# Four staging buffers for the first layer's relative-position words, with the pooling buffer's zero fill moved behind the bias build

A Trainium2 kernel in raw Bass, reviewed for correctness before it was run.

## The reference

~~~python
import jax, jax.numpy as jnp
from jax import lax
import numpy as np
D_MODEL = 1024
BATCH = 1
SEQ = 256
DEPTH = 2
D_MIX = D_MODEL
D_POOL = D_MIX // 2
POOL_WINDOWS = (2, 4, 8, 16)
N_POOL_GROUPS = len(POOL_WINDOWS)
POOL_GROUP_DIM = D_POOL // N_POOL_GROUPS
D_ATTN = D_MIX - D_POOL
NA_HEAD_DIM = 32
NA_HEADS = D_ATTN // NA_HEAD_DIM
D_IN = D_POOL + 3 * D_ATTN
GRID_W = 64
NA_KH_MAX = 8
NA_KW = 16
D_FF = 4 * D_MODEL
N_EXPERTS = 8
TOP_K = 2
D_FF_EXPERT = (7 * D_MODEL) // 2
MOE_BLOCK = 256
RMS_EPS = 1e-6
N_DENSE = (DEPTH + 1) // 2
N_MOE = DEPTH // 2
kernel_name = 'hybrid_pool_natten_moe_encoder'
def rmsnorm(x, g):
    xf = x.astype(jnp.float32)
    y = xf * lax.rsqrt(jnp.mean(xf * xf, axis=-1, keepdims=True) + RMS_EPS)
    return (y * g.astype(jnp.float32)).astype(x.dtype)
def pool_mixer(u, pool_w, pool_scale):
    S = u.shape[1]
    uf = u.astype(jnp.float32)
    cs = jnp.concatenate([jnp.zeros_like(uf[:, :1]), jnp.cumsum(uf, axis=1)], axis=1)
    t = np.arange(S)
    outs = []
    for g, w in enumerate(POOL_WINDOWS):
        c_lo, c_hi = g * POOL_GROUP_DIM, (g + 1) * POOL_GROUP_DIM
        lo = np.clip(t - w // 2, 0, S)
        hi = np.clip(t + w - w // 2, 0, S)
        csg = cs[:, :, c_lo:c_hi]
        win_mean = (csg[:, hi] - csg[:, lo]) / (hi - lo).astype(np.float32)[None, :, None]
        delta = (win_mean - uf[:, :, c_lo:c_hi]).astype(u.dtype)
        outs.append(jnp.einsum('bsc,cd->bsd', delta, pool_w[g]))
    return jnp.concatenate(outs, axis=-1) * pool_scale
def neighbourhood_attention(q, k, v, rpb):
    B, S = q.shape[0], q.shape[1]
    rows = S // GRID_W
    kh = min(NA_KH_MAX, rows)
    qg = (q * (NA_HEAD_DIM ** -0.5)).reshape(B, rows, GRID_W, NA_HEADS, NA_HEAD_DIM)
    kg = k.reshape(B, rows, GRID_W, NA_HEADS, NA_HEAD_DIM)
    vg = v.reshape(B, rows, GRID_W, NA_HEADS, NA_HEAD_DIM)
    cols = np.arange(GRID_W)
    c0 = np.clip(cols - NA_KW // 2, 0, GRID_W - NA_KW)
    col_idx = c0[:, None] + np.arange(NA_KW)[None, :]
    dc = col_idx - cols[:, None] + (NA_KW - 1)
    def one_row(r):
        r0 = jnp.clip(r - kh // 2, 0, rows - kh)
        k_rows = lax.dynamic_slice_in_dim(kg, r0, kh, axis=1)
        v_rows = lax.dynamic_slice_in_dim(vg, r0, kh, axis=1)
        k_nb = k_rows[:, :, col_idx]
        v_nb = v_rows[:, :, col_idx]
        q_row = lax.dynamic_index_in_dim(qg, r, axis=1, keepdims=False)
        s = jnp.einsum('bchd,bicjhd->bhcij', q_row, k_nb, preferred_element_type=jnp.float32)
        dr = r0 + jnp.arange(kh) - r + (NA_KH_MAX - 1)
        bias = rpb[:, dr[:, None, None], dc[None, :, :]]
        s = s + jnp.transpose(bias, (0, 2, 1, 3)).astype(jnp.float32)[None]
        p = jax.nn.softmax(s.reshape(B, NA_HEADS, GRID_W, kh * NA_KW), axis=-1)
        p = p.reshape(B, NA_HEADS, GRID_W, kh, NA_KW).astype(v.dtype)
        return jnp.einsum('bhcij,bicjhd->bchd', p, v_nb)
    out = lax.map(one_row, jnp.arange(rows))
    return jnp.transpose(out, (1, 0, 2, 3, 4)).reshape(B, S, D_ATTN)
def swiglu(x, wg, wu, wd):
    a = jnp.einsum('bsd,df->bsf', x, wg)
    b = jnp.einsum('bsd,df->bsf', x, wu)
    return jnp.einsum('bsf,fd->bsd', jax.nn.silu(a) * b, wd)
def moe_swiglu(h, w_router, w_gate, w_up, w_down):
    B, S, D = h.shape
    T = B * S
    xt = h.reshape(T, D)
    logits = jnp.einsum('td,de->te', xt, w_router, preferred_element_type=jnp.float32)
    top_logit, top_idx = lax.top_k(logits, TOP_K)
    gates = jax.nn.softmax(top_logit, axis=-1)
    A = T * TOP_K
    e_flat = top_idx.reshape(A)
    g_flat = gates.reshape(A)
    tok_flat = jnp.repeat(jnp.arange(T, dtype=jnp.int32), TOP_K)
    order = jnp.argsort(e_flat)
    e_sorted = e_flat[order]
    counts = jnp.bincount(e_flat, length=N_EXPERTS)
    padded = (counts + MOE_BLOCK - 1) // MOE_BLOCK * MOE_BLOCK
    start = jnp.cumsum(counts) - counts
    pad_end = jnp.cumsum(padded)
    pad_start = pad_end - padded
    dest = pad_start[e_sorted] + (jnp.arange(A) - start[e_sorted])
    n_blocks = (A + MOE_BLOCK - 1) // MOE_BLOCK + N_EXPERTS
    n_rows = n_blocks * MOE_BLOCK
    row_tok = jnp.zeros((n_rows,), jnp.int32).at[dest].set(tok_flat[order])
    row_gate = jnp.zeros((n_rows,), jnp.float32).at[dest].set(g_flat[order])
    block_expert = jnp.minimum(
        jnp.searchsorted(pad_end, jnp.arange(n_blocks) * MOE_BLOCK, side='right'), N_EXPERTS - 1)
    def run_block(args):
        tok, gate, e = args
        xb = xt[tok]
        a = xb @ w_gate[e]
        b = xb @ w_up[e]
        y = (jax.nn.silu(a) * b) @ w_down[e]
        return y * gate[:, None].astype(y.dtype)
    ys = lax.map(run_block, (row_tok.reshape(n_blocks, MOE_BLOCK),
                             row_gate.reshape(n_blocks, MOE_BLOCK), block_expert))
    out = jnp.zeros((T, D), h.dtype).at[row_tok].add(ys.reshape(n_rows, D).astype(h.dtype))
    return out.reshape(B, S, D)
def setup_inputs(seed: int = 0) -> dict:
    key = jax.random.key(seed)
    ks = jax.random.split(key, 17)
    f32 = jnp.float32
    def nrm(k, shape, scale):
        return jax.random.normal(k, shape, f32) * scale
    def gain(k, shape):
        return 1.0 + 0.05 * jax.random.normal(k, shape, f32)
    return {
        'x': nrm(ks[0], (BATCH, SEQ, D_MODEL), 1.0),
        'mix_norm_pre': gain(ks[1], (DEPTH, D_MODEL)),
        'mix_norm_post': gain(ks[2], (DEPTH, D_MODEL)),
        'ffn_norm_pre': gain(ks[3], (DEPTH, D_MODEL)),
        'ffn_norm_post': gain(ks[4], (DEPTH, D_MODEL)),
        'w_in': nrm(ks[5], (DEPTH, D_MODEL, D_IN), D_MODEL ** -0.5),
        'pool_w': nrm(ks[6], (DEPTH, N_POOL_GROUPS, POOL_GROUP_DIM, POOL_GROUP_DIM), POOL_GROUP_DIM ** -0.5),
        'pool_scale': gain(ks[7], (DEPTH, D_POOL)),
        'na_rpb': nrm(ks[8], (DEPTH, NA_HEADS, 2 * NA_KH_MAX - 1, 2 * NA_KW - 1), 0.1),
        'w_out': nrm(ks[9], (DEPTH, D_MIX, D_MODEL), D_MIX ** -0.5),
        'dense_w_gate': nrm(ks[10], (N_DENSE, D_MODEL, D_FF), D_MODEL ** -0.5),
        'dense_w_up': nrm(ks[11], (N_DENSE, D_MODEL, D_FF), D_MODEL ** -0.5),
        'dense_w_down': nrm(ks[12], (N_DENSE, D_FF, D_MODEL), D_FF ** -0.5),
        'moe_router': nrm(ks[13], (N_MOE, D_MODEL, N_EXPERTS), D_MODEL ** -0.5),
        'moe_w_gate': nrm(ks[14], (N_MOE, N_EXPERTS, D_MODEL, D_FF_EXPERT), D_MODEL ** -0.5),
        'moe_w_up': nrm(ks[15], (N_MOE, N_EXPERTS, D_MODEL, D_FF_EXPERT), D_MODEL ** -0.5),
        'moe_w_down': nrm(ks[16], (N_MOE, N_EXPERTS, D_FF_EXPERT, D_MODEL), D_FF_EXPERT ** -0.5),
    }
def reference(x, mix_norm_pre, mix_norm_post, ffn_norm_pre, ffn_norm_post, w_in, pool_w,
              pool_scale, na_rpb, w_out, dense_w_gate, dense_w_up, dense_w_down,
              moe_router, moe_w_gate, moe_w_up, moe_w_down):
    B, S, _ = x.shape
    h = x
    for layer in range(DEPTH):
        hn = rmsnorm(h, mix_norm_pre[layer])
        proj = jnp.einsum('bsd,de->bse', hn, w_in[layer])
        u = proj[..., :D_POOL]
        q = proj[..., D_POOL:D_POOL + D_ATTN].reshape(B, S, NA_HEADS, NA_HEAD_DIM)
        k = proj[..., D_POOL + D_ATTN:D_POOL + 2 * D_ATTN].reshape(B, S, NA_HEADS, NA_HEAD_DIM)
        v = proj[..., D_POOL + 2 * D_ATTN:].reshape(B, S, NA_HEADS, NA_HEAD_DIM)
        y_pool = pool_mixer(u, pool_w[layer], pool_scale[layer])
        y_na = neighbourhood_attention(q, k, v, na_rpb[layer])
        mix = jnp.einsum('bse,ed->bsd', jnp.concatenate([y_pool, y_na], axis=-1), w_out[layer])
        h = h + rmsnorm(mix, mix_norm_post[layer])
        hn = rmsnorm(h, ffn_norm_pre[layer])
        j = layer // 2
        if layer % 2 == 0:
            f = swiglu(hn, dense_w_gate[j], dense_w_up[j], dense_w_down[j])
        else:
            f = moe_swiglu(hn, moe_router[j], moe_w_gate[j], moe_w_up[j], moe_w_down[j])
        h = h + rmsnorm(f, ffn_norm_post[layer])
    return h
_drawn_inputs = setup_inputs
def setup_inputs(seed=0):
    import zlib
    import numpy as np
    out = dict(_drawn_inputs(seed))
    spreads = {}
    factors = {}
    for name, (base, spread) in spreads.items():
        noise = np.random.default_rng([zlib.crc32(name.encode()), seed]).standard_normal(out[name].shape)
        drawn = base * np.exp(spread * noise) if base else spread * noise
        out[name] = __import__('jax').numpy.asarray(drawn.astype(out[name].dtype))
    for name, factor in factors.items():
        out[name] = (out[name] * factor).astype(out[name].dtype)
    return out
~~~

## The kernel before

This version passed the check below.

Parts that the change does not touch are left out, as marked.

~~~python
from contextlib import ExitStack
import concourse.bass as bass
from concourse import mybir
from concourse.alu_op_type import AluOpType as ALU
ACT = mybir.ActivationFunctionType
AX = mybir.AxisListType
F32 = mybir.dt.float32
F32R = mybir.dt.float32r
I32 = mybir.dt.int32
P = 128
D = 1024
DT = D // P
S = 256
NT = S // P
DEPTH = 2
C4 = 512
C2 = 256
HEADS = 16
HD = 32
ROWS, COLS = 4, 64
QC = 32
WIN = 40
WIN0 = 24
KWIN = 16
RPB_H, RPB_R = 15 * 31, 31
RW = 3 * RPB_H + 3 * RPB_R + (WIN - 1) + 8 + 1
MASKED = -1e30
EPS = 1e-6
POOL_PAD = 8
FE = 3584
DBLOCKS = 4096 // C4
NE = 8
CAP = 96
PAIR = 64
ITEM_CAP = (CAP, PAIR, CAP, CAP, PAIR, CAP, CAP, PAIR)
ITEM_RANK = (0, 5, 1, 2, 6, 3, 4, 7)
TRIPLES = 2
EXTRA = 5
ITEMS = NE + EXTRA
FH = FE // 2
FJ = FH // 4
DJ = D // 4
FT = FH // P
Q = 32
TG = CAP // Q
GROUPS = 8
RING = 3
STAGE = 3
MIX_LOADS = 6
DENSE_LOADS = 3 * DBLOCKS
MOE0 = 2 * MIX_LOADS + DENSE_LOADS
assert 2 * MOE0 % STAGE == 0
UNIT = FE
SLOTS = 8
# ... lines 55 to 59 left out
DENSE = ffn_order(DBLOCKS)
UNITS = 3 * DT
TURNS = UNITS // SLOTS
HALF_UNITS = DT // 2
BANKS = 2 * TG
PARTS = BANKS - 1
assert UNITS % SLOTS == 0 and HALF_UNITS * UNIT == FT * D
K_ID, K_TRI, K_ONE = 0, P, 2 * P
K_IOTA = 3 * P
K_MASK = K_IOTA + P
K_EDGE = K_MASK + 2 * WIN
K_LT = K_EDGE + 64
K_KEY = K_LT + 64
K_RANK = K_KEY + NE
K_EID = K_RANK + NE
K_CAP = K_EID + NE
K_ZERO = K_CAP + NE
K_EPS = K_ZERO + 2
K_ALL = K_EPS + 1
def mixing_first_load(layer):
    return layer * (MIX_LOADS + DENSE_LOADS)
def hybrid_encoder(nc, x, mix_pre, mix_post, ffn_pre, ffn_post, w_in, pool_w, pool_scale, rpb,
                   w_out, d_gate, d_up, d_down, router, e_gate, e_up, e_down, consts, out):
    with ExitStack() as ctx:
        def sem(name):
            return ctx.enter_context(nc.semaphore(name))
        plan_top = [-(-nc.sbuf_base // 32) * 32]
        def sb(name, shape, dt=F32, over=None, skip=0):
            size = 4
            for n in shape[1:]:
                size *= n
            if over is None:
                at = plan_top[0]
                plan_top[0] += -(-size // 32) * 32
            else:
                at = addr[over] + skip
            addr[name] = at
            return nc.alloc_sbuf_tensor_at(name, shape, dt, offset=at)
        addr = {}
        ring = sb("ring", [P, RING, 8 * C4])
# ... lines 100 to 113 left out
        kT = sb("kT", [P, 4, S])
        vv = sb("vv", [P, NT, C4])
        uT = sb("uT", [P, 4, S + 2 * POOL_PAD])
        win_a = sb("win_a", [P, S + 2 * POOL_PAD])
        win_b = sb("win_b", [P, S + 2 * POOL_PAD])
        bias = sb("bias", [P, HEADS * 2 * ROWS * WIN])
        prob = sb("prob", [P, 2, 4, ROWS, COLS])
        pt23 = sb("pt23", [P, 2, D])
        poolw = sb("poolw", [P, 4, P])
        ypT_lo = sb("ypT_lo", [P, 4, S], F32R)
        delta = sb("delta", [P, 4, S])
        negmax = sb("negmax", [P, 2, 4])
        sums = sb("sums", [P, 2, 4])
        rinv = sb("rinv", [P, 2, 4])
        router_hi = sb("router_hi", [P, DT, NE], F32R)
        router_lo = sb("router_lo", [P, DT, NE], F32R)
        rt = sb("rt", [P, 512])
        item_pos = sb("item_pos", [P, NT, ITEMS + 1])
        item_gate = sb("item_gate", [P, NT, ITEMS + 1])
        cur = sb("cur", [P, 3, NT])
        plan = sb("plan", [1, 8], I32)
        order = sb("order", [1, 8], I32)
        assert plan_top[0] <= nc.sbuf_usable_end
        pt01 = sb("pt01", [P, 2, D], over="hs")
        assert 4 * RW <= 4 * 2 * D
        rwords = (sb("rwords_a", [P, RW], over="pt23"),
                  sb("rwords_b", [P, RW], over="ypT_lo"))
        win_c = sb("win_c", [P, S + 2 * POOL_PAD], over="qT")
        win_d = sb("win_d", [P, S + 2 * POOL_PAD], over="qT", skip=2048)
        lgT = sb("lgT", [NE, S], over="win_a")
        ypT_hi = sb("ypT_hi", [P, 4, S], F32R, over="kT")
        yaT_hi = sb("yaT_hi", [P, 4, S], F32R, over="prob")
        yaT_lo = sb("yaT_lo", [P, 4, S], F32R, over="prob", skip=4 * 4 * S)
        dhid_hi = sb("dhid_hi", [P, 4, S], F32R, over="qT")
        dhid_lo = sb("dhid_lo", [P, 4, S], F32R, over="kT")
        dsilu = sb("dsilu", [P, 2, C4], over="vv")
        facc = sb("facc", [P, NT, D], over="prob")
        hid = sb("hid", [P, 2, TG, FJ], over="hT_hi")
        e = hid[:, :, :, :].rearrange("p h s (t r) -> p h s t r", r=Q)
        hidp = sb("hidp", [P, 2, FT, Q], over="hT_hi", skip=4 * 2 * TG * FJ)
        xT = sb("xT", [P, DT, CAP], over="poolw")
        y = sb("y", [P, TG, DJ], over="poolw", skip=4 * DT * CAP)
        pickw = sb("pickw", [P, NT, TG * P], over="poolw", skip=4 * (DT * CAP + TG * DJ))
        pick = sb("pick", [P, NT, CAP], over="poolw", skip=4 * (DT * CAP + TG * DJ + NT * TG * P))
        spread = sb("spread", [P, NT, TG, P], over="w_hi", skip=4 * 3 * UNIT)
        units = [sb("unit0", [P, UNIT], over="bias")]
        units += [sb(f"unit{k}", [P, UNIT], over="ring", skip=4 * 8 * C4 * (k - 1)) for k in range(1, 4)]
        units += [sb(f"unit{k}", [P, UNIT], over="w_hi", skip=4 * UNIT * (k - 4)) for k in range(4, 7)]
        units += [sb("unit7", [P, UNIT], over="qT")]
        ident = cst[:, K_ID:K_ID + P]
        tri = cst[:, K_TRI:K_TRI + P]
# ... lines 165 to 175 left out
        def query_order(ap):
            v = ap.rearrange("p (r b c) -> p r b c", b=2, r=ROWS)
            a = [list(d) for d in v.ap]
            return bass.AP(v.tensor, v.offset + QC - 1, a[:-1] + [[-1, QC]])
        def token_order(ap):
            v = ap.rearrange("p (n c) -> p n c", c=QC)
            a = [list(d) for d in v.ap]
            return bass.AP(v.tensor, v.offset + QC - 1, a[:-1] + [[-1, QC]])
        def pt(k):
            t = pt01 if k < 2 else pt23
            return t[:, k % 2, :].rearrange("p (k m q) -> p k m q", k=2, m=4)
        def columns_half(ap, c):
            return ap.rearrange("p (t n) -> p t n", t=DT)[:, :, c * C2:(c + 1) * C2]
        def halves(seq, rows_first):
            out_ = []
            for c in range(2):
# ... lines 192 to 194 left out
                if rows_first:
                    out_.append((src[:, c * 8 * C2:(c + 1) * 8 * C2], hi, lo))
                else:
                    out_.append((columns_half(src, c), hi.rearrange("p (t n) -> p t n", t=DT),
                                 lo.rearrange("p (t n) -> p t n", t=DT)))
            return out_
        def rows_first(seq):
            j = seq % (MIX_LOADS + DENSE_LOADS)
            return 4 <= j < MIX_LOADS or (j >= MIX_LOADS and DENSE[j - MIX_LOADS][0] == "down")
        pa, pb, pc, pd = (ctx.enter_context(nc.psum_tensor(n, [P, 2 * C4], F32)) for n in ("pa", "pb", "pc", "pd"))
        half_landed = sem("half_landed")
        w_landed = [sem(f"w_landed{i}") for i in range(RING)]
        unit_landed = [sem(f"unit_landed{i}") for i in range(SLOTS)]
        unit_done = sem("unit_done")
        hi_ready = sem("hi_ready")
        split_ready = sem("split_ready")
        half_done = sem("half_done")
        cst_landed = sem("cst_landed")
        x_landed = sem("x_landed")
        rows_landed = sem("rows_landed")
        poolw_landed = sem("poolw_landed")
        gpre_landed = sem("gpre_landed")
        gpost_landed = sem("gpost_landed")
        router_landed = sem("router_landed")
        rwords_landed = [[sem(f"rwords_landed{layer}_{i}") for i in range(2)] for layer in range(DEPTH)]
        bias_part = sem("bias_part")
        cols_tp = sem("cols_tp")
        cols_ready = sem("cols_ready")
        squares = sem("squares")
        rms_pre = sem("rms_pre")
        hs_ready = sem("hs_ready")
        hs_tp = sem("hs_tp")
        hT_hi_ready = sem("hT_hi_ready")
        hT_ready = sem("hT_ready")
        fill_act = sem("fill_act")
        fill_dve = sem("fill_dve")
        qk_done = sem("qk_done")
        scored = sem("scored")
        negmax_ready = sem("negmax_ready")
        exp_done = sem("exp_done")
        prob_ready = sem("prob_ready")
        tp0_done = sem("tp0_done")
        tp1_done = sem("tp1_done")
        pt_dve = sem("pt_dve")
        pt_act = sem("pt_act")
# ... lines 240 to 269 left out
        cur_ready = sem("cur_ready")
        pick_ready = sem("pick_ready")
        pickw_ready = sem("pickw_ready")
        gate_done = sem("gate_done")
        up_done = sem("up_done")
        gather_done = sem("gather_done")
        x_act = sem("x_act")
        x_dve = sem("x_dve")
        spread_tp = sem("spread_tp")
        spread_ready = sem("spread_ready")
        silu_done = sem("silu_done")
        product_done = sem("product_done")
        e_ready = sem("e_ready")
        y_act = sem("y_act")
        y_dve = sem("y_dve")
        comb_done = sem("comb_done")
        facc_done = sem("facc_done")
        out_landed = sem("out_landed")
        def load_rwords(eng, layer, quarter):
            n = 4 * layer + quarter
            first = layer * HEADS * RPB_H + 4 * quarter * RPB_H + 7 * RPB_R + RPB_R // 2 - 8
            if n >= 2:
                eng.wait_ge(bias_part, 2 * (n - 1))
            for r in range(ROWS):
                src = bass.AP(rpb.tensor, first - RPB_R * r - (QC - 1), [[1, QC], [1, RW]])
                eng.dma_start(rwords[n % 2][QC * r:QC * (r + 1), :], src).then_inc(
                    rwords_landed[layer][quarter % 2], 16)
        def window_delta(eng, link, layer, g, bufs):
            w = 2 << g
            src, n = uT[:, g, :], S + 2 * POOL_PAD
            for k in range(g + 1):
                n -= 1 << k
                dst = bufs[k % 2]
                link(eng.tensor_tensor(dst[:, 0:n], src[:, 0:n], src[:, (1 << k):(1 << k) + n], ALU.add))
                src = dst
            at = POOL_PAD - w // 2
            mean = src[:, at:at + S]
            link(eng.tensor_scalar(mean, mean, 1.0 / w, None, ALU.mult))
            ends = bass.AP(src, mean.offset, [list(mean.ap[0]), [S - 8, 2], [1, 8]])
            link(eng.tensor_tensor(ends, ends, edge[:, g], ALU.mult))
            return eng.tensor_tensor(delta[:, g, :], mean, uT[:, g, POOL_PAD:POOL_PAD + S], ALU.subtract)
        MH = 2 * MOE0
        def quad(j):
            return slice(Q * j, Q * (j + 1))
        def bank(half, s):
            return (pa, pb, pc)[s][:, half * C4:half * C4 + FJ]
        def ready_count(i, half, s, groups):
            return i * BANKS + (half * TG + (TG if s == groups - 1 else s + 1))
        def bank_step(s, groups):
            return TG - s if s == groups - 1 else 1
        def bank_count(half, s, groups):
            return half * TG + s + 1 if groups == TG else (1, 3, 5)[2 * half + s]
        def count_step(half, s, groups):
            return 1 if groups == TG or half == s == 0 else 2
        down_out = (pd[:, 0:DJ], pd[:, C4:C4 + DJ], pd[:, DJ:2 * DJ])
        comb_out = (pb[:, 0:C4], pb[:, C4:2 * C4], pc[:, 0:C4], pc[:, C4:2 * C4])
        block = ctx.enter_context(nc.Block())
        @block.sync
        def _(sp):
            sp.dma_start(h[:, :, :], x[0].rearrange("(t p) n -> p t n", p=P)).then_inc(x_landed, 16)
            sp.dma_start(cst[:, :], consts).then_inc(cst_landed, 16)
            def load(seq, src, tiles):
                if seq >= RING:
                    sp.wait_ge(split_ready, 2 * (seq - RING) + 2)
                dst = ring[:, seq % RING, :].rearrange("p (t n) -> p t n", t=tiles)
                if seq == 0:
                    sp.dma_start(dst[:, :, 0:C2], src[:, :, 0:C2]).then_inc(half_landed, 16)
                    dst, src = dst[:, :, C2:C4], src[:, :, C2:C4]
                sp.dma_start(dst, src).then_inc(w_landed[seq % RING], 16)
            def by_tile(w):
                return w.rearrange("(t p) n -> p t n", p=P)
            for layer in range(DEPTH):
                s0 = mixing_first_load(layer)
                wi, wo = by_tile(w_in[layer]), by_tile(w_out[layer])
                for j, c in enumerate((1, 2, 3, 0)):
                    load(s0 + j, wi[:, :, c * C4:(c + 1) * C4], DT)
                    if layer == 0:
                        load_rwords(sp, 0, j)
                load(s0 + 4, wo[:, 4:8, :], 4)
                load(s0 + 5, wo[:, 0:4, :], 4)
                if layer == 0:
                    for j, (what, b) in enumerate(DENSE):
                        cut = slice(b * C4, (b + 1) * C4)
                        if what == "down":
                            load(MIX_LOADS + j, by_tile(d_down[0, cut]), 4)
                        else:
                            w = d_gate if what == "gate" else d_up
                            load(MIX_LOADS + j, by_tile(w[0])[:, :, cut], DT)
            def load_unit(expert, u):
                part, v = u // DT, u % DT
                if part == 2:
                    src = e_down[0, expert].rearrange("e (h p t) n -> p (e h) (t n)", h=2, p=P)
                    at = v % HALF_UNITS * UNIT
                    src = src[:, v // HALF_UNITS, at:at + UNIT]
                else:
                    src = (e_gate, e_up)[part][0, expert].rearrange("e (t p) n -> p (e t) n", p=P)[:, v, :]
                sp.dma_start(units[u % SLOTS][:, :], src).then_inc(unit_landed[u % SLOTS], 16)
            def load_item(i, expert, first=0):
                for u in range(first, UNITS):
                    sp.wait_ge(unit_done, i * UNITS + (u - SLOTS + 1))
                    load_unit(bass.ds(expert, 1), u)
            zeroth = slice(0, 1)
            sp.wait_ge(scored, GROUPS * DEPTH)
            load_unit(zeroth, 0)
            for u in range(1, 4):
                sp.wait_ge(split_ready, 2 * (MOE0 - 3 + u))
                load_unit(zeroth, u)
            sp.wait_ge(half_done, MH)
            for u in range(4, SLOTS):
                load_unit(zeroth, u)
            for u in range(SLOTS, UNITS):
                sp.wait_ge(unit_done, u - SLOTS + 1)
                load_unit(zeroth, u)
            sp.wait_ge(order_ready, 1)
            with sp.Fori(0, TRIPLES) as k:
                for n in range(1, 4):
                    expert = sp.value_load(order[0:1, bass.ds(k * 3 + n, 1)], min_val=0, max_val=NE - 1)
                    load_item(k * 3 + n, expert)
            expert = sp.value_load(order[0:1, NE - 1:NE], min_val=0, max_val=NE - 1)
            load_item(NE - 1, expert)
            sp.wait_ge(plan_ready, 1)
            extra = sp.value_load(plan[0:1, 7:8], min_val=0, max_val=EXTRA)
            with sp.Fori(0, EXTRA) as n:
                with sp.If(n < extra):
                    expert = sp.value_load(plan[0:1, bass.ds(n, 1)], min_val=0, max_val=NE - 1)
                    load_item(n + NE, expert)
            for t in range(NT):
                sp.wait_ge(h_ready, 2 * 3 + t + 1)
                sp.dma_start(out[0, t * P:(t + 1) * P, :], h[:, t, :]).then_inc(out_landed, 16)
            sp.wait_ge(out_landed, 16 * NT)
        @block.gpsimd
        def _(pool):
            steps = [0]
            def link(ins):
                steps[0] += 1
                ins.then_inc(pool_step, 1)
                pool.wait_ge(pool_step, steps[0])
            def load_gpre(n):
                src = (mix_pre if n % 2 == 0 else ffn_pre)[n // 2]
                if n:
                    pool.wait_ge(hs_ready, 2 * n)
                pool.dma_start(gpre[:, :], src.partition_broadcast(P)).then_inc(gpre_landed, 16)
            def load_gpost(n):
                src = (mix_post if n % 2 == 0 else ffn_post)[n // 2]
                if n:
                    pool.wait_ge(h_ready, 2 * n)
                pool.dma_start(gpost[:, :], src.partition_broadcast(P)).then_inc(gpost_landed, 16)
            def build_bias(layer):
                for quarter in range(4):
                    n = 4 * layer + quarter
                    pool.wait_ge(rwords_landed[layer][quarter % 2], 64 * (quarter // 2 + 1))
                    for b in range(2):
                        at = rwords[n % 2][:, 8 - 8 * b:]
                        words = bass.AP(at.tensor, at.offset,
                                        [list(at.ap[0]), [RPB_H, 4], [RPB_R, ROWS], [1, WIN]])
                        m = mask[:, b, :].unsqueeze(1).unsqueeze(1).broadcast_to([P, 4, ROWS, WIN])
                        first = 8 * (quarter // 2) + quarter % 2
                        pool.tensor_tensor(biasv[:, first:first + 7:2, b], words, m, ALU.add).then_inc(bias_part, 1)
                    if layer and quarter < 2:
                        load_rwords(pool, layer, quarter + 2)
            def window_means(layer):
                pool.wait_ge(fill_act, 4 * layer + 4)
                for g in range(3):
                    if g == 2:
                        pool.wait_ge(fill_dve, 4 * layer + 4)
                    window_delta(pool, link, layer, g, (win_a, win_b)).then_inc(delta_ready, 1)
                    pool.wait_ge(delta_ready, 3 * layer + g + 1)
            def plan_items():
                def f(c, n):
                    return rt[:, c:c + n]
                def te(ap):
# ... lines 441 to 501 left out
                        link(pool.tensor_tensor(own, own, src, ALU.mult))
                        sum_last(dst[:, :, NE + n:NE + n + 1], te(own), NE)
                    link(pool.tensor_scalar(tmp8, inc, n + 0.5, None, ALU.is_lt))
                    sum_last(row[:, n:n + 1], tmp8, NE)
                link(pool.tensor_scalar(item_pos[:, :, NE:ITEMS], item_pos[:, :, NE:ITEMS], -1.0, None, ALU.add))
                if EXTRA < 7:
                    link(pool.memset(row[:, EXTRA:7], 0.0))
                link(pool.tensor_scalar(row[:, 0:7], row[:, 0:7], float(NE - 1), None, ALU.min))
                for n in range(EXTRA):
                    compare(tmp8, numbers, row[:, n:n + 1].broadcast_to([P, NE]), ALU.is_equal)
                    link(pool.tensor_tensor(tmp8, tmp8, item_expert, ALU.mult))
                    sum_last(row[:, n:n + 1], tmp8, NE)
                link(pool.tensor_copy(row[:, 7:8], inc[:, 7:8]))
                for a, pad in ((item_pos, -1.0), (item_gate, 0.0)):
                    link(pool.memset(a[:, :, ITEMS], pad))
                pool.tensor_copy(plan[0:1, :], row[0:1, :]).then_inc(plan_ready, 1)
            load_gpre(0)
            pool.dma_start(rows[:, :], pool_scale.rearrange("l (t p) -> (l t) p", p=P)).then_inc(rows_landed, 16)
            link(pool.memset(uT[:, :, :], 0.0))
            for layer in range(DEPTH):
                if layer:
                    pool.wait_ge(pmix_done, layer)
                pool.dma_start(poolw[:, :, :], pool_w[layer].rearrange("g c d -> c g d")).then_inc(poolw_landed, 16)
                if layer == 0:
                    pool.wait_ge(cst_landed, 16)
                    build_bias(0)
                    load_gpost(0)
                    load_gpre(1)
                    pool.dma_start(router_sb[:, :, :], router[0].rearrange("(t p) e -> p t e", p=P)).then_inc(
                        router_landed, 16)
                window_means(layer)
                load_gpost(2 * layer + 1)
                if layer == 0:
                    load_gpre(2)
                    load_rwords(pool, 1, 0)
                    load_rwords(pool, 1, 1)
                    build_bias(1)
                    load_gpost(2)
                    load_gpre(3)
            pool.wait_ge(half_done, MH)
            pool.memset(facc[:, :, :].rearrange("p t n -> p (t n)"), 0.0).then_inc(facc_done, 1)
            plan_items()
        @block.tensor
        def _(pe):
            mm = pe.matmul
# ... lines 547 to 553 left out
            def transposes(n):
                for t in range(NT):
                    pe.wait_ge(hs_ready, 2 * n + t + 1)
                    bank = (pc, pd)[t]
                    for dt in range(DT):
                        ins = pe.transpose(bank[:, dt * P:(dt + 1) * P], hs[:, t, dt * P:(dt + 1) * P], ident)
                        if dt % 4 == 3:
                            ins.then_inc(hs_tp, 1)
                pe.wait_ge(hT_ready, 4 * n + 3)
            def mixing(layer):
                h0 = 2 * mixing_first_load(layer)
                def fill(f, part):
                    if part == 0 and f >= 2:
                        pe.wait_ge((fill_act, fill_dve)[f % 2], 4 * layer + f // 2)
                    parts = [w.rearrange("p (t n) -> p t n", t=DT) for w in split_half(h0 + f)]
                    dst = pc[:, (f % 2) * C4 + part * C2:(f % 2) * C4 + (part + 1) * C2]
                    for dt in range(DT):
                        if (f, part, dt) == (0, 0, 4):
                            pe.wait_ge(hT_ready, 4 * (2 * layer + 1))
                        tok = (hT_hi[:, dt, :], hT_lo[:, dt, :])
                        if f in (4, 5):
                            still = [a[:, part * P:(part + 1) * P] for a in tok]
                            moving = [w[:, dt, :] for w in parts]
                        else:
                            still = [w[:, dt, part * P:(part + 1) * P] for w in parts]
                            moving = tok
# ... lines 580 to 582 left out
                def scores(g):
                    b, mp, rp = g // 4, g % 4 // 2, g % 2
                    if g == 0:
                        pe.wait_ge(fill_act, 4 * layer + 2)
                        pe.wait_ge(fill_dve, 4 * layer + 2)
                    else:
                        pe.wait_ge(scored, GROUPS * layer + g)
                    for mi in range(2):
# ... lines 591 to 679 left out
            def dense():
                h0 = 2 * MIX_LOADS
                for j, (what, b) in enumerate(DENSE):
                    for c in range(2):
# ... lines 684 to 697 left out
                        else:
                            parts = [w.rearrange("p (t n) -> p t n", t=DT) for w in parts]
                            if b:
                                pe.wait_ge(dsilu_ready if what == "gate" else dprod_ready, 2 * (b - 1) + c + 1)
                            bank = (pc if what == "gate" else pd)[:, c * C4:(c + 1) * C4]
                            for f in range(2):
                                for dt in range(DT):
                                    if (j, c, f, dt) == (0, 0, 0, 4):
                                        pe.wait_ge(hT_ready, 4 * 2)
                                    ins = product(bank[:, f * S:(f + 1) * S], [w[:, dt, f * P:(f + 1) * P] for w in parts],
                                                  (hT_hi[:, dt, :], hT_lo[:, dt, :]), dt == 0, dt == DT - 1)
                        ins.then_inc(half_done, 1)
            def routing():
                pe.wait_ge(router_ready, 1)
                for dt in range(DT):
                    if dt == 4:
                        pe.wait_ge(hT_ready, 4 * 4)
                    for w in (router_hi, router_lo):
                        for part in (hT_hi, hT_lo):
# ... lines 717 to 845 left out
        def _(act):
# ... lines 847 to 866 left out
            def pre_norm(n):
                for t in range(NT):
                    if n == 0:
                        act.wait_ge(x_landed, 16)
                    else:
                        act.wait_ge(h_ready, 2 * (n - 1) + t + 1)
                    rms(hs[:, t, :], h[:, t, :], 2 * n + t).then_inc(rms_pre, 1)
# ... lines 874 to 879 left out
            def post_norm(n, value):
                act.preload_act_table(ACT.Sqrt)
                for t in range(NT):
                    if n == 3:
                        act.wait_ge(facc_done, value + t + 1)
                    elif t == 0:
                        act.wait_ge(tile0_done, n + 1)
                    else:
                        act.wait_ge(half_done, value)
                    if n == 1:
                        act.wait_ge(bias_part, 8 * DEPTH)
                    src = facc[:, t, :] if n == 3 else (pa, pb)[t][:, :]
                    rms(pt23[:, t, :], src, 8 + 2 * n + t).then_inc(rms_post, 1)
            def mixing(layer):
# ... lines 894 to 903 left out
                def exps(g):
                    b = g // 4
                    act.wait_ge(negmax_ready, GROUPS * layer + g + 1)
                    for m in range(4):
                        p = prob[:, g % 2, m, :, WIN0 * b:WIN0 * b + WIN]
                        ins = act.activation(p, p, ACT.Exp, bias=negmax[:, g % 2, m:m + 1],
                                             accum_out=sums[:, g % 2, m:m + 1])
                    ins.then_inc(exp_done, 1)
                def probs_out(g):
                    act.wait_ge(tp1_done, GROUPS * layer + g + 1)
                    if g >= 4:
                        act.wait_ge(pv_done, GROUPS * layer + g - 3)
                    act.activation(pt(g % 4)[:, 1], pb[:, C4:2 * C4].rearrange("p (m q) -> p m q", m=4),
                                   ACT.Copy).then_inc(pt_act, 1)
                split_to(h0 + 3)
                act.preload_act_table(ACT.Exp)
                fill_q()
                split_to(h0 + 5)
                fill(2, kT[:, 0:2, :])
                split_to(h0 + 6)
                for g in range(GROUPS):
                    exps(g)
                    if g:
                        probs_out(g - 1)
                    if g == 1:
                        fill(4, vv[:, :, 0:C2])
                    if g == 5:
                        fill(6, uT[:, 0:2, POOL_PAD:POOL_PAD + S])
                    if g % 2:
                        split_to(h0 + 7 + g // 2)
                probs_out(7)
                for b in range(2):
                    act.wait_ge(pv_done, GROUPS * layer + 4 * (b + 1))
                    dst = yaT_hi[:, :, :].rearrange("p e (r c) -> p (e r) c", r=ROWS)[:, :, QC * b:QC * (b + 1)]
                    act.activation(dst, token_order(pd[:, b * C4:(b + 1) * C4]), ACT.Copy).then_inc(yaT_hi_ready, 1)
                split_to(h0 + 11)
                if layer:
                    act.wait_ge(router_landed, 16)
                    act.activation(router_hi[:, :, :], router_sb[:, :, :], ACT.Copy).then_inc(router_hi_ready, 1)
                else:
                    act.wait_ge(cols_ready, 1)
                act.wait_ge(pmix_done, layer + 1)
                for g in range(4):
                    c = 4 * layer + g
                    ins = act.activation(ypT_hi[:, g, :], pc[:, g * S:(g + 1) * S], ACT.Copy, scale=cols[:, c:c + 1])
                ins.then_inc(ypT_hi_ready, 1)
                split_to(h0 + 14 if layer == 0 else h0 + 12)
            def dense():
                h0 = 2 * MIX_LOADS
# ... lines 953 to 972 left out
            def expert_item(i, groups, after, first=False):
                for half in range(2):
                    for s in range(groups):
                        if (half, s) == (1, groups - 1):
                            act.wait_ge(unit_done, i * UNITS + DT)
                        else:
                            act.wait_ge(gate_done, i * PARTS + bank_count(half, s, groups))
                        act.activation(hid[:, half, s, :], bank(half, s), ACT.Silu).then_inc(
# ... lines 981 to 988 left out
                if groups == TG:
                    act.activation(y[:, 0:3:2, :], pd[:, 0:2 * DJ].rearrange("p (s n) -> p s n", n=DJ), ACT.Copy).then_inc(
                        y_act, 1)
                else:
                    act.activation(y[:, 0, :], down_out[0], ACT.Copy).then_inc(y_act, 1)
            act.preload_act_table(ACT.Sqrt)
# ... lines 995 to 1023 left out
        def _(dve):
# ... lines 1025 to 1038 left out
            def pre_norm(n):
# ... lines 1040 to 1045 left out
                for t in range(NT):
                    for k in range(2):
                        dve.wait_ge(hT_hi_ready, 4 * n + 2 * t + k + 1)
                        part = (slice(None), slice(4 * k, 4 * k + 4), slice(t * P, (t + 1) * P))
                        dve.tensor_tensor(hT_lo[part],
                                          (pc, pd)[t][:, k * C4:(k + 1) * C4].rearrange("p (a n) -> p a n", a=4),
                                          hT_hi[part].bitcast(F32), ALU.subtract).then_inc(hT_ready, 1)
            def post_norm(n, value):
                dve.wait_ge(gpost_landed, 16 * (n + 1))
# ... lines 1055 to 1069 left out
            def mixing(layer):
# ... lines 1071 to 1080 left out
                def add_bias(g):
                    b = g // 4
                    if g == 0:
                        dve.wait_ge(bias_part, 8 * (layer + 1))
                    if g >= 2:
                        dve.wait_ge(tp1_done, GROUPS * layer + g - 1)
                    if g % 4 < 2:
                        c = WIN if b == 0 else 0
                        dve.memset(prob[:, g % 2, :, :, c:c + COLS - WIN].rearrange("p m i j -> p (m i) j"), 0.0)
                    dve.wait_ge(qk_done, GROUPS * layer + g + 1)
                    win = prob[:, g % 2, :, :, WIN0 * b:WIN0 * b + WIN]
                    sc = pa[:, :].rearrange("p (m n) -> p m n", m=4)[:, :, 0:ROWS * WIN].rearrange(
                        "p m (i j) -> p m i j", i=ROWS)
# ... lines 1094 to 1099 left out
                def normalise(g):
                    win = prob[:, g % 2, :, :, WIN0 * (g // 4):WIN0 * (g // 4) + WIN]
                    r = rinv[:, g % 2, :]
                    dve.wait_ge(exp_done, GROUPS * layer + g + 1)
# ... lines 1104 to 1112 left out
                        pt_dve, 1)
                split_to(h0 + 3)
                if layer == 0:
                    dve.wait_ge(cols_tp, 1)
                    dve.tensor_copy(cols[:, :], pb[:, 0:8]).then_inc(cols_ready, 1)
                split_to(h0 + 4)
                fill_q()
                split_to(h0 + 6)
                fill(3, kT[:, 2:4, :])
                for g in range(GROUPS):
                    add_bias(g)
                    if g:
                        probs_out(g - 1)
                    if g % 2 == 0 and g:
                        split_to(h0 + 6 + g // 2)
                    normalise(g)
                    if g == 3:
                        fill(5, vv[:, :, C2:C4])
                fill(7, uT[:, 2:4, POOL_PAD:POOL_PAD + S])
                probs_out(7)
                for b in range(2):
                    dve.wait_ge(yaT_hi_ready, 2 * layer + b + 1)
                    cut = [a[:, :, :].rearrange("p e (r c) -> p (e r) c", r=ROWS)[:, :, QC * b:QC * (b + 1)]
                           for a in (yaT_lo, yaT_hi)]
                    dve.tensor_tensor(cut[0], token_order(pd[:, b * C4:(b + 1) * C4]), cut[1].bitcast(F32),
                                      ALU.subtract).then_inc(yaT_ready, 1)
                split_to(h0 + 10)
                dve.wait_ge(fill_dve, 4 * layer + 4)
                window_delta(dve, link, layer, 3, (win_c, win_d)).then_inc(delta_dve_ready, 1)
                split_to(h0 + 11)
                if layer:
                    dve.wait_ge(router_hi_ready, 1)
                    dve.tensor_tensor(router_lo[:, :, :], router_sb[:, :, :], router_hi[:, :, :].bitcast(F32),
                                      ALU.subtract).then_inc(router_ready, 1)
                dve.wait_ge(ypT_hi_ready, layer + 1)
                for g in range(4):
                    c = 4 * layer + g
                    ins = dve.scalar_tensor_tensor(out=ypT_lo[:, g, :], in0=pc[:, g * S:(g + 1) * S],
                                                   scalar=cols[:, c:c + 1], in1=ypT_hi[:, g, :].bitcast(F32),
                                                   op0=ALU.mult, op1=ALU.subtract)
                ins.then_inc(ypT_ready, 1)
                split_to(h0 + 14 if layer == 0 else h0 + 12)
            def dense():
                h0 = 2 * MIX_LOADS
# ... lines 1157 to 1313 left out
_INS = ['x', 'mix_norm_pre', 'mix_norm_post', 'ffn_norm_pre', 'ffn_norm_post', 'w_in', 'pool_w', 'pool_scale',
# ... lines 1315 to 1343 left out
def kernel(**inputs):
# ... lines 1345 to 1349 left out
    for name in _INS:
        a = np.ascontiguousarray(inputs[name])
        arrays[f"in_{name}"] = a
        args.append(nc.dram_tensor(f"in_{name}", a.shape, mybir.dt.from_np(a.dtype), kind="ExternalInput").ap())
    consts = shape_constants()
    arrays["in_consts"] = consts
    args.append(nc.dram_tensor("in_consts", consts.shape, F32, kind="ExternalInput").ap())
    args.append(nc.dram_tensor("out", (1, S, D), F32, kind="ExternalOutput").ap())
# ... lines 1358 to 1361 left out
~~~

## The change

The change lets all four quarters of the first layer's relative-position words be loaded early, each into its own buffer and with its own completion semaphore, so the sync queue no longer waits for the bias build between quarters. The two extra buffers lie over `prob` and `vv`, which are free until attention starts. Since the last one reaches into `uT`, the zero fill of `uT` moves behind the bias build, and a new semaphore, `pads_ready`, announces it to the engines that fill `uT`. The bias build is also held until the first normalised activations are ready, and the second layer keeps its two-buffer scheme.

~~~diff
--- before.py
+++ after.py
@@ -136,9 +136,11 @@
         assert plan_top[0] <= nc.sbuf_usable_end
         pt01 = sb("pt01", [P, 2, D], over="hs")
         assert 4 * RW <= 4 * 2 * D
         rwords = (sb("rwords_a", [P, RW], over="pt23"),
-                  sb("rwords_b", [P, RW], over="ypT_lo"))
+                  sb("rwords_b", [P, RW], over="ypT_lo"),
+                  sb("rwords_c", [P, RW], over="prob"),
+                  sb("rwords_d", [P, RW], over="vv"))
         win_c = sb("win_c", [P, S + 2 * POOL_PAD], over="qT")
         win_d = sb("win_d", [P, S + 2 * POOL_PAD], over="qT", skip=2048)
         lgT = sb("lgT", [NE, S], over="win_a")
         ypT_hi = sb("ypT_hi", [P, 4, S], F32R, over="kT")
@@ -215,10 +217,11 @@
         poolw_landed = sem("poolw_landed")
         gpre_landed = sem("gpre_landed")
         gpost_landed = sem("gpost_landed")
         router_landed = sem("router_landed")
-        rwords_landed = [[sem(f"rwords_landed{layer}_{i}") for i in range(2)] for layer in range(DEPTH)]
+        rwords_landed = [[sem(f"rwords_landed{layer}_{i}") for i in range(4)] for layer in range(DEPTH)]
         bias_part = sem("bias_part")
+        pads_ready = sem("pads_ready")
         cols_tp = sem("cols_tp")
         cols_ready = sem("cols_ready")
         squares = sem("squares")
         rms_pre = sem("rms_pre")
@@ -284,17 +287,19 @@
         y_dve = sem("y_dve")
         comb_done = sem("comb_done")
         facc_done = sem("facc_done")
         out_landed = sem("out_landed")
+        def word_buffer(layer, quarter):
+            return rwords[quarter % 2 if layer else quarter]
         def load_rwords(eng, layer, quarter):
             n = 4 * layer + quarter
             first = layer * HEADS * RPB_H + 4 * quarter * RPB_H + 7 * RPB_R + RPB_R // 2 - 8
-            if n >= 2:
+            if layer:
                 eng.wait_ge(bias_part, 2 * (n - 1))
             for r in range(ROWS):
                 src = bass.AP(rpb.tensor, first - RPB_R * r - (QC - 1), [[1, QC], [1, RW]])
-                eng.dma_start(rwords[n % 2][QC * r:QC * (r + 1), :], src).then_inc(
-                    rwords_landed[layer][quarter % 2], 16)
+                eng.dma_start(word_buffer(layer, quarter)[QC * r:QC * (r + 1), :], src).then_inc(
+                    rwords_landed[layer][quarter], 16)
         def window_delta(eng, link, layer, g, bufs):
             w = 2 << g
             src, n = uT[:, g, :], S + 2 * POOL_PAD
             for k in range(g + 1):
@@ -342,10 +347,11 @@
                 s0 = mixing_first_load(layer)
                 wi, wo = by_tile(w_in[layer]), by_tile(w_out[layer])
                 for j, c in enumerate((1, 2, 3, 0)):
                     load(s0 + j, wi[:, :, c * C4:(c + 1) * C4], DT)
-                    if layer == 0:
-                        load_rwords(sp, 0, j)
+                    if layer == 0 and j == 1:
+                        for quarter in range(4):
+                            load_rwords(sp, 0, quarter)
                 load(s0 + 4, wo[:, 4:8, :], 4)
                 load(s0 + 5, wo[:, 0:4, :], 4)
                 if layer == 0:
                     for j, (what, b) in enumerate(DENSE):
@@ -415,12 +421,11 @@
                     pool.wait_ge(h_ready, 2 * n)
                 pool.dma_start(gpost[:, :], src.partition_broadcast(P)).then_inc(gpost_landed, 16)
             def build_bias(layer):
                 for quarter in range(4):
-                    n = 4 * layer + quarter
-                    pool.wait_ge(rwords_landed[layer][quarter % 2], 64 * (quarter // 2 + 1))
+                    pool.wait_ge(rwords_landed[layer][quarter], 64)
                     for b in range(2):
-                        at = rwords[n % 2][:, 8 - 8 * b:]
+                        at = word_buffer(layer, quarter)[:, 8 - 8 * b:]
                         words = bass.AP(at.tensor, at.offset,
                                         [list(at.ap[0]), [RPB_H, 4], [RPB_R, ROWS], [1, WIN]])
                         m = mask[:, b, :].unsqueeze(1).unsqueeze(1).broadcast_to([P, 4, ROWS, WIN])
                         first = 8 * (quarter // 2) + quarter % 2
@@ -516,16 +521,18 @@
                     link(pool.memset(a[:, :, ITEMS], pad))
                 pool.tensor_copy(plan[0:1, :], row[0:1, :]).then_inc(plan_ready, 1)
             load_gpre(0)
             pool.dma_start(rows[:, :], pool_scale.rearrange("l (t p) -> (l t) p", p=P)).then_inc(rows_landed, 16)
-            link(pool.memset(uT[:, :, :], 0.0))
             for layer in range(DEPTH):
                 if layer:
                     pool.wait_ge(pmix_done, layer)
                 pool.dma_start(poolw[:, :, :], pool_w[layer].rearrange("g c d -> c g d")).then_inc(poolw_landed, 16)
                 if layer == 0:
                     pool.wait_ge(cst_landed, 16)
+                    pool.wait_ge(hT_ready, 4)
                     build_bias(0)
+                    pool.wait_ge(bias_part, 8)
+                    pool.memset(uT[:, :, :], 0.0).then_inc(pads_ready, 1)
                     load_gpost(0)
                     load_gpre(1)
                     pool.dma_start(router_sb[:, :, :], router[0].rearrange("(t p) e -> p t e", p=P)).then_inc(
                         router_landed, 16)
@@ -927,8 +934,9 @@
                         probs_out(g - 1)
                     if g == 1:
                         fill(4, vv[:, :, 0:C2])
                     if g == 5:
+                        act.wait_ge(pads_ready, 1)
                         fill(6, uT[:, 0:2, POOL_PAD:POOL_PAD + S])
                     if g % 2:
                         split_to(h0 + 7 + g // 2)
                 probs_out(7)
@@ -1127,8 +1135,9 @@
                         split_to(h0 + 6 + g // 2)
                     normalise(g)
                     if g == 3:
                         fill(5, vv[:, :, C2:C4])
+                dve.wait_ge(pads_ready, 1)
                 fill(7, uT[:, 2:4, POOL_PAD:POOL_PAD + S])
                 probs_out(7)
                 for b in range(2):
                     dve.wait_ge(yaT_hi_ready, 2 * layer + b + 1)
~~~

## The check

The check is the build for the chip, then a run in the instruction-level simulator with its race detector on. The run must end, and the outputs must be finite and agree with the reference within bounds. The ways it can end:

A. it passes
B. a data race: two accesses to the same memory (SBUF, PSUM or DRAM) that nothing orders, a PSUM bank conflict among them
C. a semaphore race: a wait that different increments can meet, or an increment or clear that is not ordered with a wait and can change what the wait sees
D. deadlock or hang: instructions wait on each other for ever, whether the build finds the cycle, the simulator stops, or the run times out
E. NaN or inf turns up in an output or on the way
F. wrong values: finite, but they differ from the reference by more than the check allows
G. a read of memory that was never written or still holds another tile's data, or an access out of bounds
H. the build refuses the kernel: no space, an operand or instruction that the hardware rules do not allow, or a check of the builder such as low-precision accumulation
I. the chip stops the program with an error

## The review, before the run

**Sizes.** `RW` is 1395 + 93 + 39 + 8 + 1 = 1536 words, or 6144 bytes per partition.
- `pt23` and `prob` hold 8192 bytes each, so `rwords_a` and `rwords_c` fit inside them.
- `rwords_b` covers `ypT_lo` (4096) and 2048 bytes of `delta`, as before.
- `rwords_d` covers `vv` (4096) and the first 2048 bytes of `uT`, which is row 0 and most of row 1.
- The furthest word read is 8 + 1395 + 93 + 39 = 1535, inside the buffer.

**`uT`, the riskiest place.** The DMA of quarter 3 writes its head, gpsimd reads it in `build_bias(0)`, then gpsimd clears it.
- The read follows `pool.wait_ge(rwords_landed[layer][quarter], 64)`.
- The clear follows `pool.wait_ge(bias_part, 8)`. Each quarter increments twice, so 8 means that all eight adds have finished.
- The old clear at kernel start, which would have raced with the DMA, is gone.
- The fills follow: ACT has `act.wait_ge(pads_ready, 1)` before `fill(6, ...)`, and DVE has the same wait before `fill(7, ...)`.
- Pool's later reads of the pads wait on `fill_act`, which ACT raises only after `pads_ready`. Dropping `link` around the memset therefore loses no order.
- DVE's own window 3 follows its own wait.
- In layer 1 the count is already 1 and nothing overwrites the pads, because `word_buffer` returns only `rwords[0]` and `rwords[1]` there.

**`prob`.** Quarter 2 is read by gpsimd. The first DVE write is the memset in `add_bias(0)`, which comes after `dve.wait_ge(bias_part, 8 * (layer + 1))`. The memset's 24 columns and the 40-column window replace every stale word in each half.

**`vv`.** ACT's `fill(4, ...)` comes after `exps(0)`, hence after `negmax_ready`, which DVE raises only after the bias wait. DVE's `fill(5, ...)` comes after `add_bias(3)`. Both halves are rewritten before use.

**`pt23`, `ypT_lo` and `delta`.** In layer 0 they are written once by DMA before any other visible use. Attention, window and post-norm writes come after bias count 8 or later.

**Layer 1 reuse.** `load_rwords(pool, 1, 0)` and `(1, 1)` wait for `bias_part` 6 and 8. Quarters 2 and 3 wait for 10 and 12, exactly when quarters 0 and 1 of that layer have been read. `load_gpre(2)` still waits for `hs_ready` 4, so earlier uses of `pt23` are over. ACT still waits for 16 before `post_norm(1)` writes it.

**Semaphores.** Each `rwords_landed[layer][quarter]` gets four DMAs of 16, and its only wait is for the full 64, so no partial mixture can satisfy it. `pads_ready` gets one increment. Pool's `steps` counter starts one lower and stays consistent, since waits use `steps[0]`. Five more semaphores on roughly a hundred stay below the 256 on the core, of which some are reserved.

**Deadlock.** `pool.wait_ge(hT_ready, 4)` needs DVE's `pre_norm(0)` (2 tiles times 2 halves). That needs x, the constants and `load_gpre(0)`, all issued earlier. Nothing visible in that path waits for the bias. SP no longer waits for the bias in layer 0. At `j == 1` it issues sixteen row DMAs after two ring loads that need no slot back. ACT's wait at `g == 5` is for a clear that follows the bias directly, and attention already needs the bias.

**Build and numerics.** Overlays at fixed offsets were already used in this way. The bias adds read at the same offsets within a buffer and with the same masks; in layer 0, quarters 2 and 3 read from the two extra buffers. `n` is gone from `build_bias` with no use left, and `load_rwords` still defines it. No arithmetic changes.

**Least trust.** The `vv`/`uT` spill deserves the least trust, along with omitted code that might touch `prob`, `vv` or `uT` before attention. The visible uses (`yaT`, `facc`, `dsilu`, `unit7`) all come later.

Chances: A 0.92, B 0.03, C 0.01, D 0.01, E 0.005, F 0.01, G 0.005, H 0.01, I 0.00.

Forecast: A

## The result

The version passed the check. It also gave the right result on a Trainium2 chip.

## An earlier try

An earlier version of this change failed with a data race:

~~~text
RaceCondition: Single-core race (core 0)
WRITE(uT_66) without proper synchronization with prior op READ(rwords_d_90) which is Pool instruction #15, but this WRITE is only synchronized with Pool instructions through #4.
Prior Instruction I-1086 :  PL TensorTensor wait:S[rwords_landed0_3]>=64 out=[dt.float32@bias_69_set+2880:[[5120, 128], [640, 4], [1, 160]]] in=[dt.float32@rwords_d_90_set+8:[[1536, 128], [465, 4], [31, 4], [1, 40]], dt.float32@cst_59_set+512:[[755, 128], [0, 4], [0, 4], [1, 40]]] op=AluOpType.add  update:S[bias_part]++1
Current Instruction I-1088 :  PL Memset out=[dt.float32@uT_66_set:[[1088, 128], [1, 1088]]] mode=Const constant=0  update:S[pool_step]++1
~~~

From that version to this one:

~~~diff
--- before.py
+++ after.py
@@ -214,18 +214,19 @@
         cst_landed = sem("cst_landed")
         x_landed = sem("x_landed")
         rows_landed = sem("rows_landed")
         poolw_landed = sem("poolw_landed")
         gpre_landed = sem("gpre_landed")
         gpost_landed = sem("gpost_landed")
         router_landed = sem("router_landed")
         rwords_landed = [[sem(f"rwords_landed{layer}_{i}") for i in range(4)] for layer in range(DEPTH)]
         bias_part = sem("bias_part")
+        pads_ready = sem("pads_ready")
         cols_tp = sem("cols_tp")
         cols_ready = sem("cols_ready")
         squares = sem("squares")
         rms_pre = sem("rms_pre")
         hs_ready = sem("hs_ready")
         hs_tp = sem("hs_tp")
         hT_hi_ready = sem("hT_hi_ready")
         hT_ready = sem("hT_ready")
         fill_act = sem("fill_act")
@@ -523,19 +524,20 @@
             pool.dma_start(rows[:, :], pool_scale.rearrange("l (t p) -> (l t) p", p=P)).then_inc(rows_landed, 16)
             for layer in range(DEPTH):
                 if layer:
                     pool.wait_ge(pmix_done, layer)
                 pool.dma_start(poolw[:, :, :], pool_w[layer].rearrange("g c d -> c g d")).then_inc(poolw_landed, 16)
                 if layer == 0:
                     pool.wait_ge(cst_landed, 16)
                     pool.wait_ge(hT_ready, 4)
                     build_bias(0)
-                    link(pool.memset(uT[:, :, :], 0.0))
+                    pool.wait_ge(bias_part, 8)
+                    pool.memset(uT[:, :, :], 0.0).then_inc(pads_ready, 1)
                     load_gpost(0)
                     load_gpre(1)
                     pool.dma_start(router_sb[:, :, :], router[0].rearrange("(t p) e -> p t e", p=P)).then_inc(
                         router_landed, 16)
                 window_means(layer)
                 load_gpost(2 * layer + 1)
                 if layer == 0:
                     load_gpre(2)
                     load_rwords(pool, 1, 0)
@@ -927,18 +929,19 @@
                 fill(2, kT[:, 0:2, :])
                 split_to(h0 + 6)
                 for g in range(GROUPS):
                     exps(g)
                     if g:
                         probs_out(g - 1)
                     if g == 1:
                         fill(4, vv[:, :, 0:C2])
                     if g == 5:
+                        act.wait_ge(pads_ready, 1)
                         fill(6, uT[:, 0:2, POOL_PAD:POOL_PAD + S])
                     if g % 2:
                         split_to(h0 + 7 + g // 2)
                 probs_out(7)
                 for b in range(2):
                     act.wait_ge(pv_done, GROUPS * layer + 4 * (b + 1))
                     dst = yaT_hi[:, :, :].rearrange("p e (r c) -> p (e r) c", r=ROWS)[:, :, QC * b:QC * (b + 1)]
                     act.activation(dst, token_order(pd[:, b * C4:(b + 1) * C4]), ACT.Copy).then_inc(yaT_hi_ready, 1)
                 split_to(h0 + 11)
@@ -1127,18 +1130,19 @@
                 for g in range(GROUPS):
                     add_bias(g)
                     if g:
                         probs_out(g - 1)
                     if g % 2 == 0 and g:
                         split_to(h0 + 6 + g // 2)
                     normalise(g)
                     if g == 3:
                         fill(5, vv[:, :, C2:C4])
+                dve.wait_ge(pads_ready, 1)
                 fill(7, uT[:, 2:4, POOL_PAD:POOL_PAD + S])
                 probs_out(7)
                 for b in range(2):
                     dve.wait_ge(yaT_hi_ready, 2 * layer + b + 1)
                     cut = [a[:, :, :].rearrange("p e (r c) -> p (e r) c", r=ROWS)[:, :, QC * b:QC * (b + 1)]
                            for a in (yaT_lo, yaT_hi)]
                     dve.tensor_tensor(cut[0], token_order(pd[:, b * C4:(b + 1) * C4]), cut[1].bitcast(F32),
                                       ALU.subtract).then_inc(yaT_ready, 1)
                 split_to(h0 + 10)
~~~

## Which parts matter

Each of these was run through the same check:

- the change without its part at lines 291 to 296 (from `if n >= 2:`) of the kernel before: deadlocked ("DeadlockException: Deadlock detected! / simulate(): machine quiescent with 70 timeline(s) still parked — deadlock: /   core 0 I-10416: parked on SemWait { wait: SyncWait { sync_type: semaphore, id: 131, ant_name: Some("bias_part"), wait_mode: sem_ge_imm, wait_value: Some(8), wait_reg: None }, receive_overhead_ns: 7 }")
- the change without its part at lines 520 to 528 (from `link(pool.memset(uT[:, :, :], 0.0))`) of the kernel before: failed with a data race ("RaceCondition: Single-core race (core 0) / WRITE(rwords_d_90) without proper synchronization with prior op WRITE(uT_66) which is Pool instruction #7, but this WRITE is only synchronized with Pool instructions through #4. The current op is SDMA packets on HWDGE queue of SP (qSPDynamicHW) engines 0,1,2,3,4,5,6,7,8,9,10,11,12,13,14,15 (#17 on engine 0). / Prior Instruction I-1073 :  PL Memset out=[dt.float32@uT_66_set:[[1088, 128], [1, 1088]]] mode=Const constant=0  update:S[pool_step]++1")

## Why

**The zero fill of `uT` against the bias adds.** `rwords_d` lies over `vv`, which is 4096 bytes. Its 6144 bytes reach 2048 bytes into `uT`. The adds of quarter 3 read those bytes, and the zero fill then overwrites them. Both run on gpsimd, so code order looks sufficient.

The earlier try decides this point. It had the zero fill in the same place, without the wait, and failed with "WRITE(uT_66) without proper synchronization with prior op READ(rwords_d_90)". The write was ordered after Pool instructions "through #4", while the read was #15. Its `link` waits after the memset, which does nothing for the adds in front of it.

This version has `pool.wait_ge(bias_part, 8)` before the memset. Four quarters with two increments each make 8, so the wait is met only when every add has finished.

**The zero fill against the load.** If the zero fill stayed at kernel start, nothing would order it with SP's load of quarter 3. The run without the part from line 520 shows this: "WRITE(rwords_d_90) without proper synchronization with prior op WRITE(uT_66)". In the passing version the load comes first, then `pool.wait_ge(rwords_landed[layer][quarter], 64)`, the adds, the wait for 8 and the memset.

**The zero fill against the fills of `uT`.** A count of 8 in `bias_part` says nothing about the memset that follows it. `act.wait_ge(pads_ready, 1)` and `dve.wait_ge(pads_ready, 1)` supply the missing edge. Without them the zero fill could race with, or erase, projected values. The earlier try lacked them too, but it stopped at the other race, so their absence alone is not run.

**Loads and waits must name the same semaphore.** Without the part from line 291, the loader keeps `rwords_landed[layer][quarter % 2]`, so quarter 2 increments index 0. In code order, Pool's third trip through `build_bias(0)` first waits for `rwords_landed[0][2]` to reach 64. Only after that come the adds that lift `bias_part` above 4.

DVE's `add_bias(0)` waits for `bias_part` 8 and so depends on those adds. Pool in turn waits for an increment that no instruction makes. The message shows a wait for 8 on `bias_part`; it does not name the engine, so tying it to DVE is a reading of the code. This run does not show that the old guard `if n >= 2:` would deadlock by itself (not run).

**One semaphore for each quarter.** All sixteen row loads may now be in flight together. The old pairing was safe because quarters 2 and 3 waited for `bias_part`. With that guard gone and the semaphores still shared, increments from two quarters could mix and meet a wait for 64 early (not run). The Trainium skill's "DMA: Bandwidth & Descriptors" describes this for two transfers that share one semaphore.

**`prob` and `vv`.** DVE's first visible write to `prob` follows `dve.wait_ge(bias_part, 8 * (layer + 1))`. The fills of `vv` come after that wait, directly on DVE and through `negmax_ready` on ACT (the line that raises `negmax_ready` is among those left out).

**Layer 1.** `word_buffer` returns only the first two buffers, so the pads of `uT` stay zero. Quarters 2 and 3 wait for 10 and 12, the counts at which quarters 0 and 1 of that layer have been read.

**Not settled.** No run leaves out `pool.wait_ge(hT_ready, 4)` alone, and the visible code shows no memory hazard that needs it. No timing is shown either.

## On a chip

The result states that this version was also right on a Trainium2 chip, but one correct output does not prove the absence of races; that rests on the simulator's race detector. Whether the earlier try would give wrong numbers on a chip is not shown: the Trainium skill's "GPSIMD Engine Reference" reports stale reads where a Pool instruction reads partitions that another core wrote, whereas the adds and the zero fill each leave every core on its own partitions. That concerns the reported race alone; the earlier try's missing `pads_ready` waits are an order between engines, which this does not cover.

## The review in hindsight

The forecast was right. The deciding step was the size of the spill: `rwords_d` "covers `vv` (4096) and the first 2048 bytes of `uT`". That made `uT` the place to trace from load to add to zero fill to fill. The review then closed each edge with a line, among them `pool.wait_ge(bias_part, 8)`, where "8 means that all eight adds have finished". Both data races shown above lie on that chain: the earlier try lacked this wait, and the run with the zero fill left at kernel start raced with the load, as the review had said of the old clear.

Its check that each `rwords_landed[layer][quarter]` gets four increments of 16 against a wait for 64 is the count that breaks in the deadlocked run.

One point was left thin. The adds and the zero fill sit on the same engine, and the review quoted the wait without saying that program order on Pool would not have been enough. The earlier try failed on exactly that.

## What to carry to other kernels

When a staging buffer is laid over other tensors, compute its end in bytes and list every tensor it reaches, then order each access to those tensors, reads and writes, against the staging load and its reads. Do this also when both accesses are on one engine: the race detector refused a Pool memset that followed Pool reads only in program order. A wait placed after an instruction does not order that instruction behind earlier ones. When semaphores are split by index, change the incrementing side and the waiting side together, or a wait may never be met.
